# A change to a kernel

A Trainium2 kernel in raw Bass. Each change is traced through the code before it is run; then its result is given, and at the end why.

## The inputs

From the reference program:

~~~python
D_MODEL = 1024
BATCH = 1
SEQ = 256
DEPTH = 2
HEAD_DIM = 64
CONV_CH = 256
CONV_K = 31
SC_CH = 256
SC_K = 3
SWA_Q_HEADS = 4
SWA_KV_HEADS = 2
WINDOW = 128
BLOCK = 128
FOX_HEADS = 4
N_BUCKETS = 32
MAX_DISTANCE = 128
D_FF = 2816
N_BRANCH = 4
EPS = 1e-6
NEG_INF = -1e30
SWA_COLS = (SWA_Q_HEADS + 2 * SWA_KV_HEADS) * HEAD_DIM
FOX_COLS = 3 * FOX_HEADS * HEAD_DIM + FOX_HEADS
_SIZES = (CONV_CH, CONV_CH,
          SC_CH, SC_CH, SC_CH,
          SWA_Q_HEADS * HEAD_DIM, SWA_KV_HEADS * HEAD_DIM, SWA_KV_HEADS * HEAD_DIM,
          FOX_HEADS * HEAD_DIM, FOX_HEADS * HEAD_DIM, FOX_HEADS * HEAD_DIM, FOX_HEADS,
          N_BRANCH * D_MODEL)
SPLITS = tuple(int(s) for s in np.cumsum(_SIZES)[:-1])
IN_COLS = int(sum(_SIZES))
DEPTH_2 = 4
N_MIXERS = 3
MEM_LEN = 256
DA_HEADS = 8
DA_QK_DIM = 64
DA_V_DIM = 2 * DA_QK_DIM
Q_BLOCK = 128
REL_BUCKETS = 32
REL_MAX_DIST = 128
HG_EXPAND = 128
HG_HEADS = D_MODEL // HG_EXPAND
HG_V_DIM = D_MODEL // HG_HEADS
def setup_inputs(seed=0):
    out = dict(first_inputs(seed))
    for name, value in second_inputs(seed + 1).items():
        if name != "x":
            out[name + "_2"] = value
    return out
def setup_inputs(seed=0):
    import zlib
    import numpy as np
    out = dict(_drawn_inputs(seed))
    spreads = {}
    factors = {'conf_ln_b': 3.394,
     'swa_q_norm': 5.982,
     'swa_k_norm': 6.171,
     'swa_sink': 3.17,
     'fox_q_norm': 4.54,
     'fox_k_norm': 4.076,
     'norm_cross_2': 8.0,
     'norm_ffn_2': 3.164,
     'norm_mem_2': 8.0,
     'norm_final_2': 2.804,
     'da_lk1_2': 4.837,
     'da_lk2_2': 8.0,
     'da_subln_2': 4.53,
     'hg_lower_bounds_2': 6.729,
     'hg_onorm_2': 7.809,
     'sg_vnorm_2': 8.0}
    for name, (base, spread) in spreads.items():
        noise = np.random.default_rng([zlib.crc32(name.encode()), seed]).standard_normal(out[name].shape)
        drawn = base * np.exp(spread * noise) if base else spread * noise
        out[name] = __import__('jax').numpy.asarray(drawn.astype(out[name].dtype))
    for name, factor in factors.items():
        out[name] = (out[name] * factor).astype(out[name].dtype)
    return out
~~~

## The kernel

This version passes the check below. Parts that the changes do not touch are left out, as marked.

~~~python
import math
import numpy as np
import concourse.bass as bass
from concourse import mybir
F32 = mybir.dt.float32
F32R = mybir.dt.float32r
I32 = mybir.dt.int32
ALU = mybir.AluOpType
ACT = mybir.ActivationFunctionType
AX = mybir.AxisListType
P = 128
T = 256
TB = T // P
D = 1024
KD = D // P
DFF = 2816
FP = DFF // 256
UW = 2048
RING = 5
# ... lines 20 to 22 left out
CK, SK = 31, 3
NB = 32
PERIOD = 384
EPS = 1e-6
NEG = -1e30
# ... lines 28 to 34 left out
UNITS = L1 * (2 * 3 * FP + 34) + sum({"diff": 16, "hgrn": 20, "sgu": 12}[m] + 16 + 3 * FP for m in MIXERS)
# ... lines 36 to 53 left out
PCOL, NPAR = param_columns()
# ... lines 55 to 57 left out
def shape_constants():
# ... lines 59 to 82 left out
    for n, last in enumerate((128, 256)):
        row = np.where((dist >= 0) & (dist < last), bucket, NB)
        hot[row, n * PERIOD + np.arange(PERIOD)] = 1.0
    return c, hot
def build(nc, w_units, params_d, consts_d, hot_d, rel_d, x_d, mem_d, ws_d, bs_d, out_d,
          table_d, units=UNITS, stop_after=None):
# ... lines 89 to 95 left out
    raw = sb("raw", RING * UW)
    wl = sb("wl", RING * UW, F32R, offset=at[0] - 4 * RING * UW)
    wh = sb("wh", RING * UW, F32R)
    x = sb("x", KD * T)
    acts_at = at[0]
    ah = sb("ah", KD * T, F32R)
    al = sb("al", KD * T, F32R)
# ... lines 103 to 105 left out
    par = sb("par", NPAR)
# ... lines 107 to 117 left out
    def w(name, first, width, dt=F32):
# ... lines 119 to 124 left out
    sp = w("sp", 1088, 2 * (SK - 1 + T))
# ... lines 126 to 160 left out
    onehot = w("onehot", 10480, 2 * PERIOD)
    rel = w("rel", 11248, 16)
    trow = w("trow", 11264, 2 * PERIOD)
    def chunks(t, n=KD):
        return t[:, 0:n * T].rearrange("p (c t) -> p c t", c=n)
    def pcol(name, c=0, width=1, rows=P):
        first, size = PCOL[name]
        assert c + width <= size
        return par[0:rows, first + c:first + c + width]
    def ccol(name):
        first, size = CCOL[name]
        return con[:, first:first + size]
    ident = ccol("ident")
    G = [nc.alloc_psum_tensor(f"G{i}", [P, 512], F32) for i in range(4)]
    S = [nc.alloc_psum_tensor(f"S{i}", [P, 1024], F32) for i in range(2)]
    sem = {}
    def semaphore(name):
        sem[name] = nc.alloc_semaphore(name)
        return sem[name]
    raw_landed = [semaphore(f"raw_landed{i}") for i in range(RING)]
    high_ready = semaphore("high_ready")
# ... lines 182 to 187 stand in the diff
    memory_in = semaphore("memory_in")
    ones_ready = semaphore("ones_ready")
# ... lines 190 to 199 left out
    acts_ready = semaphore("acts_ready")
# ... lines 201 to 219 left out
    mixed_in = semaphore("mixed_in")
    vec_to_pe = semaphore("vec_to_pe")
    pe_to_vec = semaphore("pe_to_vec")
# ... lines 223 to 225 left out
    table_out = semaphore("table_out")
    bias_in = semaphore("bias_in")
    trow_ready = semaphore("trow_ready")
# ... lines 229 to 233 left out
    class Seen:
        def __init__(self):
            self.taken, self.given, self.last = {}, {}, None
        def next(self, s, k=1):
            self.taken[s.name] = self.taken.get(s.name, 0) + k
            return self.taken[s.name]
        def one(self, s):
            self.given[s.name] = self.given.get(s.name, 0) + 1
            self.last = s
            return 1
        def sofar(self, s):
            return self.given[s.name]
        def latest(self):
            return self.last, self.given[self.last.name]
# ... lines 248 to 262 left out
    def groups_cross():
        return [dict(nk=T, turn=range(4)) for g in range(2)]
# ... lines 265 to 278 stand in the diff
                    sp.wait_ge(unit_done, RING * i + (j + 1 - RING))
                    sp.dma_start(raw[:, j * UW:(j + 1) * UW], w_units[i * RING + j, :, :])\
                        .then_inc(raw_landed[j], 16)
            for c2 in range(KD // 2):
                sp.wait_ge(result, c2 + 1)
                sp.dma_start(out_d[:, 512 * c2:512 * (c2 + 1)], full[:, 512 * c2:512 * (c2 + 1)])\
                    .then_inc(stored, 16)
            sp.wait_ge(stored, 16 * (KD // 2))
        @block.gpsimd
        def _(pool):
            def low(n, j):
                pool.wait_ge(high_ready, n + 1)
# ... lines 291 to 297 stand in the diff
        def _(pe):
            c = Seen()
            unit = [0]
            gbank, sbank = [0], [0]
            expect = {}
            gfree, sfree = {}, {}
            def bank(ring, nxt, free, by, signals=1):
# ... lines 305 to 308 left out
                expect[by.name] = expect.get(by.name, 0) + signals
                free[k] = (by, expect[by.name])
                return ring[k % len(ring)]
            def g_bank(by):
                return bank(G, gbank, gfree, by)
            def s_bank(by, signals=1):
                return bank(S, sbank, sfree, by, signals)
            def g_bank_until(by, count):
                k = gbank[0]
                gbank[0] += 1
                if k - len(G) in gfree:
                    pe.wait_ge(*gfree[k - len(G)])
                gfree[k] = (by, count)
                return G[k % len(G)]
            def wcut(t, j, first, width):
                return t[:, j * UW + first:j * UW + first + width]
# ... lines 325 to 330 left out
            def features(out, j, xh, xl, fcs=2, col=256):
                for fc in range(fcs):
                    for k in range(KD):
                        parts = [(wcut(wh, j, k * 256 + fc * P, P), wcut(wl, j, k * 256 + fc * P, P),
# ... lines 335 to 344 stand in the diff
                        ins = product(out[:, fc * 256:fc * 256 + T], parts, k == 0 and fc == 0, k == KD - 1,
                                      skip_group_check=True)
                return ins
            def tokens_by_input(out, j, xh, xl, acts):
                for k in range(KD):
                    if k % 2 == 0:
                        pe.wait_ge(acts, c.next(acts))
                    for tb in range(TB):
                        a = k * T + tb * P
                        parts = [(xh[:, a:a + P], xl[:, a:a + P], wcut(wh, j, k * 256, 256), wcut(wl, j, k * 256, 256))]
# ... lines 355 to 357 left out
            def tokens(out, j, xh, xl, first=0, width=256, base=0):
                for tb in range(TB):
                    parts = [(xh[:, k * T + tb * P:k * T + tb * P + P], xl[:, k * T + tb * P:k * T + tb * P + P],
                              wcut(wh, j, k * 256 + first, width), wcut(wl, j, k * 256 + first, width))
# ... lines 362 to 364 left out
            def projection(count, by, xh, xl, acts=None, kind="features"):
                for u in range(count):
                    j = unit[0] % RING
                    out = g_bank(by)
                    pe.wait_ge(low_ready, unit[0] + 1)
                    first = acts if u == 0 else None
                    if kind == "features" and first is not None:
                        ins = features_by_input(out, j, xh, xl, first)
                    elif kind == "features":
                        ins = features(out, j, xh, xl)
                    elif first is not None:
                        ins = tokens_by_input(out, j, xh, xl, first)
                    else:
                        ins = tokens(out, j, xh, xl)
# ... lines 379 to 388 left out
            def keep_warm(n):
                k = gbank[0]
                if k - len(G) in gfree:
                    pe.wait_ge(*gfree[k - len(G)])
                for _ in range(n):
                    pe.matmul(G[k % len(G)][:, 0:P], ones[:, 0:P], ones[:, 0:P], start=True, stop=True)
# ... lines 395 to 411 left out
            def ffn(memory=False):
                n0 = unit[0]
                s0, v0 = expect.get("silu_ready", 0), c.taken.get("gated_ready", 0)
                g0 = gbank[0]
# ... lines 416 to 424 stand in the diff
                for u in range(2 * FP):
                    if u < 4:
                        free = gfree.get(g0 + u - 4)
                    else:
                        free = (silu_ready, s0 + u // 2 - 1) if u % 2 == 0 else (gated_ready, v0 + u // 2 - 1)
# ... lines 430 to 435 stand in the diff
                unit[0] += 2 * FP
                gbank[0] += 2 * FP
                expect["silu_ready"] = s0 + FP
                for k in range(4):
                    u = 2 * FP - 4 + k
# ... lines 441 to 446 stand in the diff
                    pe.wait_ge(gated_ready, u + (r0 + 1))
                    pe.wait_ge(low_ready, n + 1)
                    for kt in range(2):
                        for dc in range(KD):
                            out = y[dc // 4][:, (dc % 4) * T:(dc % 4 + 1) * T]
                            parts = [(wcut(wh, j, kt * D + dc * P, P), wcut(wl, j, kt * D + dc * P, P),
                                      gh[:, src + kt * T:src + kt * T + T],
                                      gl[:, src + kt * T:src + kt * T + T])]
                            ins = product(out, parts, first and kt == 0 and dc % 2 == 0,
                                          last and kt == 1, skip_group_check=True)
                    ins.then_inc(unit_done, 1)
                for u in range(FP - 2):
                    down((n1 + u) % RING, u, n1 + u, u * 512, u == 0, False)
                pe.wait_ge(gated_ready, r0 + FP)
                pe.wait_ge(low_ready, n1 + FP)
                for pair in range(KD // 2):
                    for u in (FP - 2, FP - 1):
                        j = (n1 + u) % RING
                        for dc in (2 * pair, 2 * pair + 1):
                            out = y[dc // 4][:, (dc % 4) * T:(dc % 4 + 1) * T]
                            parts = [(wcut(wh, j, kt * D + dc * P, P), wcut(wl, j, kt * D + dc * P, P),
# ... lines 468 to 503 left out
            def head_norm(src):
# ... lines 505 to 513 left out
                for half in range(2):
                    out = s_bank(copied)
                    for k in range(4):
                        hot = ident[0:KD, 4 * half + k:4 * half + k + 1].to_broadcast([KD, P])
                        ins = pe.matmul(out[:, k * T:(k + 1) * T], hot, root[0:KD, 0:T], start=True, stop=True)
                    ins.then_inc(pe_to_vec, 1)
# ... lines 520 to 528 left out
            def mix1(l):
                projection(1, copied, ah, al, acts_ready)
                projection(1, act_out, ah, al)
# ... lines 532 to 534 left out
                for k in range(KD):
                    ins = pe.matmul(out[0:4, 0:T], sp[:, 4 * k:4 * k + 4], x[:, k * T:(k + 1) * T],
                                    start=k == 0, stop=k == KD - 1)
                ins.then_inc(pe_to_vec, 1)
                projection(4, copied, ah, al)
                keys, both = g_bank(copied), g_bank(copied)
                pe.wait_ge(low_ready, unit[0] + 1)
                j = unit[0] % RING
                features(keys, j, ah, al, fcs=1)
                tokens(both, j, ah, al).then_inc(unit_done, 1)
# ... lines 545 to 547 left out
                def branch_part(k):
# ... lines 549 to 553 left out
                    pe.wait_ge(low_ready, unit[0] + 1)
                    j = unit[0] % RING
                    pe.wait_ge(acts_ready, c.next(acts_ready))
# ... lines 557 to 577 left out
                for first, last in ((0, 4), (4, 7)):
# ... lines 579 to 584 left out
                    ins.then_inc(pe_to_vec, 1)
# ... lines 586 to 629 left out
            def diff(i):
# ... lines 631 to 679 left out
                pe.matmul(out[:, 0:2], ones[0:HD, 0:P], small[0:HD, 16:18], start=True, stop=True)\
                    .then_inc(pe_to_vec, 1)
                projection(2, copied, ah, al)
                projection(2, copied, ah, al, kind="tokens")
                for p in range(4):
# ... lines 685 to 697 left out
                    if p < 2:
                        projection(1, copied, ah, al)
# ... lines 700 to 702 left out
                projection(4, x_ready, oh, ol, acts_ready)
            def hgrn(i):
                projection(2, copied, ah, al, acts_ready)
                row_sums()
                projection(2, copied, ah, al)
                projection(4, act_out, ah, al)
                projection(4, mem_copied, mh, ml)
                projection(4, copied, ah, al, kind="tokens")
                projection(4, act_out, ah, al)
# ... lines 712 to 717 left out
                ins.then_inc(pe_to_vec, 1)
                keep_warm(WARM["gating"])
                for _ in LEVELS:
                    pe.wait_ge(vec_to_pe, c.next(vec_to_pe))
                    for half in range(2):
# ... lines 723 to 727 left out
                        ins.then_inc(pe_to_vec, 1)
                    keep_warm(WARM["level"])
                pe.wait_ge(vec_to_pe, c.next(vec_to_pe))
                for half in range(2):
# ... lines 732 to 742 left out
                    ins.then_inc(pe_to_vec, 1)
                head_norm(he)
                projection(4, x_ready, hoh, hol, acts_ready)
            def sgu(i):
                projection(2, act_out, ah, al, acts_ready, kind="tokens")
                row_sums()
                projection(2, act_out, ah, al, kind="tokens")
                projection(4, act_out, ah, al)
                projection(2, mem_copied, mh, ml)
                pe.wait_ge(vec_to_pe, c.next(vec_to_pe))
                for n in range(2):
# ... lines 754 to 757 left out
                    ins.then_inc(pe_to_vec, 1)
                projection(2, mem_copied, mh, ml)
                projection(4, x_ready, soh, sol, acts_ready)
            def cross(i):
                projection(2, copied, ah, al, acts_ready)
                row_sums()
                projection(2, copied, ah, al)
# ... lines 765 to 786 left out
                cuts = c.taken[acts_ready.name]
                for half in range(2):
                    for g in range(2):
                        if half == 0:
                            pe.wait_ge(turned_in, c.next(turned_in, TB))
                        out = g_bank(mixed_in) if g == 0 else g_bank_until(acts_ready, cuts + 2 * half + 2)
                        for n in range(4):
                            f = 4 * half + n
                            ins = pv(out[:, n * P:(n + 1) * P],
                                     lambda b: vc[:, b * D + f * P:b * D + (f + 1) * P],
# ... lines 797 to 810 stand in the diff
                if kind != "ffn" and not consts[0]:
                    pe.wait_ge(consts_in, 16)
# ... lines 813 to 817 left out
        def _(act):
            c = Seen()
            unit = [0]
# ... lines 821 to 827 stand in the diff
            def s_next():
                sbank[0] += 1
                return S[(sbank[0] - 1) % len(S)]
            def high(n, j, turn):
                act.wait_ge(raw_landed[j], 16 * turn + 16)
                act.activation(wh[:, j * UW:(j + 1) * UW], raw[:, j * UW:(j + 1) * UW], ACT.Copy)\
                    .then_inc(high_ready, 1)
            def step(k=1):
                for _ in range(k):
# ... lines 837 to 839 left out
                    elif n < units:
                        high(n, n % RING, n // RING)
# ... lines 842 to 852 left out
            def first_high(n):
                act.wait_ge(raw_landed[n], 16)
                act.activation(wh[:, n * UW:(n + 1) * UW], raw[:, n * UW:(n + 1) * UW], ACT.Copy)\
                    .then_inc(high_ready, 1)
            def cut_input(gain):
                if inputs_read[0]:
                    act.wait_ge(unit_done, inputs_read[0])
                for k in range(KD // 2):
                    act.wait_ge(x_ready, c.next(x_ready))
                    for q in (2 * k, 2 * k + 1):
# ... lines 863 to 874 stand in the diff
                    act.activation(to, x[:, k * 512:(k + 1) * 512], ACT.Square)\
                        .then_inc(input_squared, c.one(input_squared))
                if not unit[0]:
                    for n in range(2, LEAD):
                        first_high(n)
                if unit[0] + LEAD < units:
                    high(unit[0] + LEAD, (unit[0] + LEAD) % RING, (unit[0] + LEAD) // RING)
# ... lines 882 to 901 left out
            def cut(dst=ah, pairs=range(KD // 2), src=full):
                for k in pairs:
                    act.wait_ge(full_ready, c.next(full_ready))
                    act.activation(dst[:, k * 512:(k + 1) * 512], src[:, k * 512:(k + 1) * 512],
                                          ACT.Copy).then_inc(acts_high, c.one(acts_high))
# ... lines 907 to 917 left out
            def passed(count):
                step(count)
                gbank[0] += count
            def copy_memory(n, u, values=False):
                act.wait_ge(unit_done, n + 1)
                bank = g_next()
                if values:
                    to = vc[:, :].rearrange("p (b n) -> p b n", b=2)[:, :, u * 256:(u + 1) * 256]
                    ins = act.activation(to, bank[:, :].rearrange("p (b n) -> p b n", b=2), ACT.Copy)
                else:
                    ins = act.activation(kc[:, u * 512:(u + 1) * 512], bank[:, :], ACT.Copy)
# ... lines 929 to 932 left out
            def out_units():
                owed[0] = KD // 2
                gbank[0] += KD // 2
            def ffn(gain, memory=False):
                cut_input(gain)
                if memory:
                    act.dma_start(memx[:, :], mem_d).then_inc(memory_in, 16)
# ... lines 940 to 947 stand in the diff
                    if u:
                        high(n + LEAD, (n0 + u + LEAD) % RING, turn_a)
                    act.wait_ge(scaled, p + (m0 + 1))
                    if wait:
                        act.wait_ge(gated, p + (v0 - 1))
                    s = (u // 2) % 2
# ... lines 954 to 959 stand in the diff
                    if memory and u == 8:
                        act.wait_ge(memory_in, 16)
# ... lines 962 to 971 left out
                gbank[0] += 2 * FP
                c.next(gated, FP)
                c.next(scaled, FP)
                sbank[0] += 2
# ... lines 976 to 978 left out
            def exps(groups, sink=None, scale=1.0):
                def exp(g):
# ... lines 981 to 990 left out
                        ins = act.activation(small[:, half + 12:half + 16], small[:, half + 12:half + 16],
                                             ACT.Exp)
# ... lines 993 to 999 stand in the diff
                    act.dma_start(to[:, h * T:(h + 1) * T], rows[:, 0:T]).then_inc(bias_in, 16)
            def mix1(l):
# ... lines 1002 to 1006 left out
                short = S[sbank[0] % len(S)][:, 512:1024]
# ... lines 1008 to 1017 left out
                act.activation(bh[:, 512:1024], short, ACT.Copy).then_inc(acts_high, c.one(acts_high))
# ... lines 1019 to 1022 left out
                gbank[0] += 1
# ... lines 1024 to 1030 left out
                def branch_part(k):
                    step()
                    if PARTS[k % 5] == "out":
                        sbank[0] += 2
# ... lines 1035 to 1039 left out
                def cut_gated(u):
                    act.wait_ge(full_ready, c.next(full_ready))
                    act.activation(bh[:, u * 512:(u + 1) * 512], gates[12 + u][:, :], ACT.Copy)\
# ... lines 1043 to 1045 left out
                sbank[0] += 1
# ... lines 1047 to 1051 left out
                sbank[0] += 2
                branch_part(4)
                shaped = S[sbank[0] % len(S)][:, 512:1024]
# ... lines 1055 to 1061 left out
                act.activation(bh[:, 0:512], shaped, ACT.Copy).then_inc(acts_high, c.one(acts_high))
# ... lines 1063 to 1069 left out
                for g, spec in enumerate(groups_mix1()):
# ... lines 1071 to 1073 left out
                    gbank[0] += spec["nk"] // P + 1
# ... lines 1075 to 1142 left out
            def cross(i):
# ... lines 1144 to 1153 left out
                gbank[0] += 2 * TB
                oh3 = chunks(oh)
                for half in range(2):
                    for g in range(2):
                        bank = g_next()
                        act.wait_ge(heads_out, c.next(heads_out))
                        act.activation(oh3[:, 4 * half:4 * half + 4, g * P:(g + 1) * P],
                                       bank[:, :].rearrange("p (c t) -> p c t", c=4), ACT.Copy)\
                            .then_inc(acts_high, c.one(acts_high))
                out_units()
            def hgrn(i):
# ... lines 1165 to 1190 left out
                sbank[0] += 1
# ... lines 1192 to 1197 left out
                sbank[0] += 2 * len(LEVELS) + 2
# ... lines 1199 to 1203 left out
                sbank[0] += 2
# ... lines 1205 to 1207 left out
            def sgu(i):
                cut_input(f"norm_mix{i}")
                act.dma_start(swt[:, :], ws_d).then_inc(bias_in, 16)
                act.dma_start(sbs[:, :], bs_d.to_broadcast([P, 1024])).then_inc(bias_in, 16)
# ... lines 1212 to 1233 left out
                sbank[0] += 2
                step(2)
                inputs_read[0] = unit[0]
                cut(soh)
# ... lines 1238 to 1261 stand in the diff
            def s_next():
                sbank[0] += 1
                return S[(sbank[0] - 1) % len(S)]
            def step(k=1):
                unit[0] += k
            def bc(ap, n):
                return ap.unsqueeze(2).to_broadcast([ap.shape[0], ap.shape[1], n])
            flag = small[:, 92:93]
            def low(k, src, dsth, dstl):
                dve.wait_ge(acts_high, c.next(acts_high))
                dve.tensor_tensor(dstl[:, k * 512:(k + 1) * 512], src[:, k * 512:(k + 1) * 512],
                                     dsth[:, k * 512:(k + 1) * 512].bitcast(F32), ALU.subtract)\
                    .then_inc(acts_ready, c.one(acts_ready))
# ... lines 1275 to 1293 left out
            def norm(src, gain, dsth=ah, dstl=al, dst=full):
                reciprocal_root(1.0 / D)
                for k in range(KD // 2):
# ... lines 1297 to 1301 left out
                        ins.then_inc(s, c.one(s))
                    dve.wait_ge(*c.latest())
# ... lines 1304 to 1309 stand in the diff
                    for q in (2 * k, 2 * k + 1):
                        ins = dve.scalar_tensor_tensor(al[:, q * T:(q + 1) * T], x[:, q * T:(q + 1) * T],
                                                       pcol(gain, q), ah[:, q * T:(q + 1) * T].bitcast(F32),
                                                       ALU.mult, ALU.subtract)
                    ins.then_inc(acts_ready, c.one(acts_ready))
                for k in range(KD // 2):
# ... lines 1316 to 1322 stand in the diff
                    dve.wait_ge(input_squared, c.next(input_squared))
                    last = k == KD // 2 - 1
                    s = added if last else vec_step
                    dve.tensor_tensor(full[:, 0:512] if last else total, total, full[:, k * 512:(k + 1) * 512],
# ... lines 1327 to 1344 left out
            along = rr[:, 0:T].unsqueeze(1).to_broadcast([P, 2, T])
            def per_token(n):
                return rr[:, T:T + TB].unsqueeze(2).to_broadcast([P, TB, n])
# ... lines 1348 to 1353 left out
            def lows(src=full, dsth=ah, dstl=al):
                for k in range(KD // 2):
                    low(k, src, dsth, dstl)
# ... lines 1357 to 1368 left out
            def passed(count):
                step(count)
                gbank[0] += count
            def residual_units():
                def one(u):
                    step()
                    dve.wait_ge(unit_done, unit[0])
                    xs = x[:, u * 512:(u + 1) * 512]
                    dve.tensor_tensor(xs, g_next()[:, :], xs, ALU.add).then_inc(x_ready, c.one(x_ready))
                update[0] = one
            def first_input(k):
                dve.wait_ge(x_in[k], 16)
# ... lines 1381 to 1402 left out
            def ffn(gain, factor, memory=False):
                r0, s0, v0 = (c.given.get("gated_ready", 0), c.taken.get("silu_ready", 0),
# ... lines 1405 to 1415 stand in the diff
                    s = (u // 2) % 2
                    sg = full[:, s * 512:(s + 1) * 512]
                    gate, value = G[(g0 + u - 1) % 4][:, :], G[(g0 + u) % 4][:, :]
# ... lines 1419 to 1427 left out
                    dve.tensor_copy(to_h, value).then_inc(gated_high, 1)
                    dve.wait_ge(gated_high, p + (h0 + 1))
# ... lines 1430 to 1435 stand in the diff
                        lows(memn, mh, ml)
                for s, k in ((gated_ready, r0), (gated, v0), (gated_high, h0), (scaled, m0), (up_scaled, w0)):
# ... lines 1438 to 1440 left out
                gbank[0] += 2 * FP
                y, done = [s_next(), s_next()], unit[0]
                def one(k):
                    if k < KD // 2 - 1:
                        dve.wait_ge(columns_done, c.next(columns_done))
                    else:
                        dve.wait_ge(unit_done, done)
                    xs = x[:, k * 512:(k + 1) * 512]
                    dve.scalar_tensor_tensor(xs, y[k // 2][:, (k % 2) * 512:(k % 2 + 1) * 512], factor, xs,
                                                ALU.mult, ALU.add).then_inc(x_ready, c.one(x_ready))
# ... lines 1451 to 1524 left out
            def mix1(l):
                cut_input(f"mix_norm{l}")
                dve.tensor_tensor(sp[:, 0:4 * KD].rearrange("p (k h) -> p k h", h=4),
# ... lines 1528 to 1543 left out
                dve.wait_ge(pe_to_vec, c.next(pe_to_vec))
# ... lines 1545 to 1587 left out
                def low_of(src, u):
                    dve.wait_ge(acts_high, c.next(acts_high))
                    dve.tensor_tensor(bl[:, u * 512:(u + 1) * 512], src,
                                      bh[:, u * 512:(u + 1) * 512].bitcast(F32), ALU.subtract)\
                        .then_inc(acts_ready, c.one(acts_ready))
# ... lines 1593 to 1645 left out
                def low_gated(u):
                    low_of(gates[12 + u], u)
                    dve.wait_ge(acts_ready, c.sofar(acts_ready))
# ... lines 1649 to 1651 left out
                dve.wait_ge(pe_to_vec, c.next(pe_to_vec))
# ... lines 1653 to 1655 left out
                for k in range(2):
                    a = acc[:, k * T:(k + 1) * T]
                    s = copied if k else vec_step
                    dve.tensor_tensor(a, a, mean, ALU.subtract).then_inc(s, c.one(s))
# ... lines 1660 to 1667 left out
                for first, last in ((0, 4), (4, 7)):
                    dve.wait_ge(pe_to_vec, c.next(pe_to_vec))
# ... lines 1670 to 1713 left out
                def between(g):
                    for k in range(*BETWEEN[g]):
                        if k == 6:
                            low_of(shaped, 0)
                            dve.wait_ge(acts_ready, c.sofar(acts_ready))
# ... lines 1719 to 1757 left out
            def diff(i):
# ... lines 1759 to 1794 left out
                dve.wait_ge(pe_to_vec, c.next(pe_to_vec))
# ... lines 1796 to 1799 left out
                dve.scalar_tensor_tensor(small[:, 80:81], lam[:, 1:2], -init, small[:, 18:19],
                                         ALU.add, ALU.subtract).then_inc(copied, c.one(copied))
# ... lines 1802 to 1835 left out
                def cut_heads(p):
                    bank = g_next()
                    dve.wait_ge(acts_high, c.next(acts_high))
                    dve.scalar_tensor_tensor(ol[:, p * 512:(p + 1) * 512], bank[:, :], small[:, 81:82],
                                             oh[:, p * 512:(p + 1) * 512].bitcast(F32), ALU.mult, ALU.subtract)\
                        .then_inc(acts_ready, c.one(acts_ready))
# ... lines 1842 to 1887 left out
            def head_norm(chunk, dsth, dstl):
                head_roots(KD, P)
                for half in range(2):
                    dve.wait_ge(pe_to_vec, c.next(pe_to_vec))
# ... lines 1892 to 1898 left out
            def cross(i):
# ... lines 1900 to 1914 left out
                for half in range(2):
                    for g in range(2):
                        b3 = g_next()[:, :].rearrange("p (c t) -> p c t", c=4)
                        dve.wait_ge(acts_high, c.next(acts_high))
                        pieces = ((0, 4, mixed_in),) if g == 0 else ((0, 2, acts_ready), (2, 4, acts_ready))
# ... lines 1920 to 1926 left out
            def hgrn(i):
# ... lines 1928 to 1950 left out
                dve.tensor_tensor(lb, lb, e4[:, :, 0], ALU.subtract).then_inc(vec_step, c.one(vec_step))
# ... lines 1952 to 2032 left out
                dve.wait_ge(pe_to_vec, c.next(pe_to_vec))
# ... lines 2034 to 2037 left out
                for k, lv in enumerate(LEVELS):
# ... lines 2039 to 2046 left out
                    for half in range(2):
                        dve.wait_ge(pe_to_vec, c.next(pe_to_vec))
                        mask = masks[:, k * P:(k + 1) * P].unsqueeze(1).to_broadcast([P, 8, P])
# ... lines 2050 to 2054 left out
                for half in range(2):
                    dve.wait_ge(pe_to_vec, c.next(pe_to_vec))
# ... lines 2057 to 2068 left out
            def sgu(i):
# ... lines 2070 to 2075 left out
                dve.tensor_tensor(w3, w3, ccol("tril").unsqueeze(1).to_broadcast([P, 8, P]), ALU.mult)\
# ... lines 2077 to 2089 left out
                for n in range(2):
                    dve.wait_ge(pe_to_vec, c.next(pe_to_vec))
# ... lines 2092 to 2121 left out
            dve.wait_ge(ones_ready, c.sofar(ones_ready))
            dve.wait_ge(par_in, 16)
            consts = [False]
# ... lines 2125 to 2131 stand in the diff
                 "cross": lambda: cross(l)}[kind]()
            for k in range(KD // 2):
# ... lines 2134 to 2140 left out
def column_unit(a):
    return a.reshape(KD, P, 256).transpose(1, 0, 2).reshape(P, UW)
def row_unit(a):
    return a.reshape(2, P, D).transpose(1, 0, 2).reshape(P, UW)
# ... lines 2145 to 2183 left out
def parameters(v):
    out = np.zeros((P, NPAR), np.float32)
    def put(name, a):
        first, width = PCOL[name]
# ... lines 2188 to 2217 left out
def layout(v):
    consts, hot = shape_constants()
    rel = np.full((NB + 1, 12), NEG, np.float32)
    rel[0:NB, 0:4] = v["rel_bias"]
    rel[0:NB, 4:12] = v["rel_bias_2"].T
    ws = v["sg_w_s_2"][0].transpose(2, 0, 1).reshape(P, 8 * P)
    arrays = {"w_units": weight_units(v), "params": parameters(v), "consts": consts, "hot": hot,
              "rel": rel, "x_in": feature_major(v["x"][0]), "mem_in": feature_major(v["mem_2"][0]),
# ... lines 2226 to 2241 left out
~~~

## The check

Each version is built for the chip and then run in the instruction-level simulator with its race detector on. The run must end, and the outputs must be finite and agree with the reference within bounds. A version can fail by a data race, a semaphore race, a deadlock, NaN or inf, wrong values, a read of memory that it has not written, or a refusal by the build. The simulator fills memory that was never written with NaN and refuses most reads of bytes that still belong to an earlier tile.

## Change 1, to the kernel above

~~~diff
--- before.py
+++ after.py
@@ -182,6 +182,10 @@
     low_ready = semaphore("low_ready")
     unit_done = semaphore("unit_done")
     x_in = [semaphore(f"x_in{k}") for k in range(KD // 2)]
+    first_landed = [semaphore(f"first_landed_{k}") for k in range(KD // 2 - 1)]
+    par_rest = semaphore("par_rest")
+    first_high_ready = semaphore("first_high_ready")
+    first_low_ready = semaphore("first_low_ready")
     par_in = semaphore("par_in")
     tables_in = semaphore("tables_in")
     consts_in = semaphore("consts_in")
@@ -265,14 +269,18 @@
     with nc.Block() as block:
         @block.sync
         def _(sp):
-            sp.dma_start(par[:, :], params_d).then_inc(par_in, 16)
+            sp.dma_start(par[:, 0:KD], params_d[:, 0:KD]).then_inc(par_in, 16)
             for k in range(KD // 2):
-                sp.dma_start(x[:, k * 512:(k + 1) * 512], x_d[:, k * 512:(k + 1) * 512]).then_inc(x_in[k], 16)
-            sp.dma_start(raw[:, 0:UW], w_units[0, :, :]).then_inc(raw_landed[0], 16)
-            sp.dma_start(onehot[0:NB + 1, :], hot_d).then_inc(tables_in, 16)
-            sp.dma_start(rel[0:NB + 1, 0:12], rel_d).then_inc(tables_in, 16)
+                cols = slice(k * 512, (k + 1) * 512)
+                sp.dma_start(x[:, cols], x_d[:, cols]).then_inc(x_in[k], 16)
+                sp.dma_start(raw[:, cols], w_units[0, :, cols])\
+                    .then_inc(raw_landed[0] if k == KD // 2 - 1 else first_landed[k], 16)
             for n in range(1, RING):
                 sp.dma_start(raw[:, n * UW:(n + 1) * UW], w_units[n, :, :]).then_inc(raw_landed[n], 16)
+                if n == 1:
+                    sp.dma_start(onehot[0:NB + 1, :], hot_d).then_inc(tables_in, 16)
+                    sp.dma_start(rel[0:NB + 1, 0:12], rel_d).then_inc(tables_in, 16)
+            sp.dma_start(par[:, KD:NPAR], params_d[:, KD:NPAR]).then_inc(par_rest, 16)
             sp.dma_start(con[:, :], consts_d).then_inc(consts_in, 16)
             with sp.Fori(1, units // RING) as i:
                 for j in range(RING):
@@ -291,7 +299,10 @@
                 pool.tensor_tensor(wl[:, j * UW:(j + 1) * UW], raw[:, j * UW:(j + 1) * UW],
                                    wh[:, j * UW:(j + 1) * UW].bitcast(F32), ALU.subtract)\
                     .then_inc(low_ready, 1)
-            with pool.Fori(0, units // RING) as i:
+            pool.wait_ge(low_ready, 2)
+            for j in range(2, RING):
+                low(j, j)
+            with pool.Fori(1, units // RING) as i:
                 for j in range(RING):
                     low(RING * i + j, j)
         @block.tensor
@@ -335,10 +346,12 @@
                                   xh[:, k * T:(k + 1) * T], xl[:, k * T:(k + 1) * T])]
                         ins = product(out[:, fc * col:fc * col + T], parts, k == 0, k == KD - 1)
                 return ins
-            def features_by_input(out, j, xh, xl, acts):
+            def features_by_input(out, j, xh, xl, acts, pieces=False):
                 for k in range(KD):
                     if k % 2 == 0:
                         pe.wait_ge(acts, c.next(acts))
+                    if k % 2 == 0 and pieces:
+                        pe.wait_ge(*((low_ready, 1) if k == KD - 2 else (first_low_ready, k // 2 + 1)))
                     for fc in range(2):
                         parts = [(wcut(wh, j, k * 256 + fc * P, P), wcut(wl, j, k * 256 + fc * P, P),
                                   xh[:, k * T:(k + 1) * T], xl[:, k * T:(k + 1) * T])]
@@ -416,9 +429,10 @@
                 def unit_of(j, u, n, free):
                     if free is not None:
                         pe.wait_ge(*free)
-                    pe.wait_ge(low_ready, n + 1)
+                    if n:
+                        pe.wait_ge(low_ready, n + 1)
                     if u == 0:
-                        ins = features_by_input(G[g0 % 4], n0 % RING, ah, al, acts_ready)
+                        ins = features_by_input(G[g0 % 4], n0 % RING, ah, al, acts_ready, pieces=n == 0)
                     else:
                         ins = features(G[(g0 + j) % 4], (n0 + j) % RING, ah, al)
                     ins.then_inc(unit_done, 1)
@@ -430,6 +444,8 @@
                     unit_of(u, u, n0 + u, free)
                     if u == 1:
                         row_sums()
+                    if n0 == 0 and u == 2:
+                        bias_tables()
                     if memory and u == 13:
                         norm_sums(memn)
                         c.next(acts_ready, KD // 2)
@@ -441,6 +457,8 @@
                     gfree[gbank[0] - 4 + k] = ((silu_ready, s0 + u // 2 + 1) if u % 2 == 0
                                                else (gated_ready, v0 + u // 2 + 1))
                 n1 = unit[0]
+                if not n0:
+                    pe.wait_ge(trow_ready, 2)
                 y = [s_bank(x_ready, 2), s_bank(x_ready, 2)]
                 r0 = c.taken.get("gated_ready", 0)
                 def down(j, u, n, src, first, last):
@@ -797,14 +815,13 @@
                                      pt2[:, g * 1024:(g + 1) * 1024], f // 2, T)
                         ins.then_inc(heads_out, 1)
                 projection(4, x_ready, oh, ol, acts_ready)
-            pe.wait_ge(tables_in, 2 * 16)
-            for n in range(2):
-                ins = pe.matmul(G[n][0:12, 0:PERIOD], rel[0:NB + 1, 0:12],
-                                onehot[0:NB + 1, n * PERIOD:(n + 1) * PERIOD], start=True, stop=True)
-            ins.then_inc(pe_to_vec, 1)
-            gbank[0] = 2
+            def bias_tables():
+                pe.wait_ge(tables_in, 2 * 16)
+                for n in range(2):
+                    ins = pe.matmul(S[1][0:12, n * 512:n * 512 + PERIOD], rel[0:NB + 1, 0:12],
+                                    onehot[0:NB + 1, n * PERIOD:(n + 1) * PERIOD], start=True, stop=True)
+                ins.then_inc(pe_to_vec, 1)
             expect[x_ready.name] = KD // 2
-            gfree[0] = gfree[1] = (trow_ready, 2)
             pe.wait_ge(ones_ready, 3)
             consts = [False]
             for kind, blk, l, which in stages:
@@ -821,7 +838,7 @@
             early = [0]
             inputs_read = [0]
             owed = [0]
-            gbank, sbank = [2], [0]
+            gbank, sbank = [0], [0]
             def g_next():
                 gbank[0] += 1
                 return G[(gbank[0] - 1) % len(G)]
@@ -863,12 +880,17 @@
                         ins = act.activation(ah[:, q * T:(q + 1) * T], x[:, q * T:(q + 1) * T], ACT.Copy,
                                              scale=pcol(gain, q))
                     ins.then_inc(acts_high, c.one(acts_high))
+                    if not unit[0]:
+                        cols = slice(k * 512, (k + 1) * 512)
+                        last = k == KD // 2 - 1
+                        act.wait_ge(*((raw_landed[0], 16) if last else (first_landed[k], 16)))
+                        act.activation(wh[:, cols], raw[:, cols], ACT.Copy)\
+                            .then_inc(high_ready if last else first_high_ready, 1)
                     if owed[0] and owed[0] >= KD // 2 - k:
                         owed[0] -= 1
                         step()
                 first_sum = S[sbank[0] % len(S)]
                 if not unit[0]:
-                    first_high(0)
                     first_high(1)
                 for k in range(KD // 2):
                     to = full[:, k * 512:(k + 1) * 512] if k else first_sum[:, 512:1024]
@@ -940,8 +962,6 @@
                 n0, v0, m0 = unit[0], c.taken.get("gated", 0), c.taken.get("scaled", 0)
                 input_root()
                 warm(ACT.Silu)
-                if not n0:
-                    send_tables()
                 early[0] = 0
                 g0 = gbank[0]
                 def pair(u, p, n, turn_a, turn_b, wait):
@@ -954,6 +974,8 @@
                     act.activation(full[:, s * 512:(s + 1) * 512], G[(g0 + u) % 4][:, :], ACT.Silu)\
                         .then_inc(silu_ready, 1)
                     high(n + LEAD + 1, (n0 + u + LEAD + 1) % RING, turn_b)
+                    if not n0:
+                        send_tables(p)
                 for u in range(0, 2 * FP, 2):
                     n = n0 + u
                     pair(u, u // 2, n, (n + LEAD) // RING, (n + LEAD + 1) // RING, u >= 4)
@@ -993,7 +1015,7 @@
                     ins.then_inc(exp_ready, c.one(exp_ready))
                 return exp
             def load_bias(to, heads, first):
-                act.wait_ge(table_out, 2 * 16)
+                act.wait_ge(table_out, 12 * 16)
                 for h in range(heads):
                     rows = table_d[first + h, :, :].rearrange("a b -> (a b)")
                     rows = rows[P - 1:P - 1 + P * (PERIOD - 1)].rearrange("(q n) -> q n", q=P)
@@ -1238,24 +1260,27 @@
                 copy_memory(unit[0] - 2, 2)
                 copy_memory(unit[0] - 1, 3)
                 out_units()
-            def send_tables():
-                act.wait_ge(trow_ready, 2)
-                for n, heads, first in ((0, 4, 0), (1, 8, 4)):
-                    act.dma_start(table_d[first:first + heads, :, :],
-                                  trow[first:first + heads, n * PERIOD:(n + 1) * PERIOD]
-                                  .unsqueeze(1).to_broadcast([heads, P, PERIOD])).then_inc(table_out, 16)
+            def send_tables(p):
+                if p == 1:
+                    act.wait_ge(trow_ready, 2)
+                heads = {10: (10, 11)}.get(p, (p - 1,)) if p else ()
+                for head in heads:
+                    n = 0 if head < 4 else 1
+                    act.dma_start(table_d[head:head + 1, :, :],
+                                  trow[head:head + 1, n * PERIOD:(n + 1) * PERIOD]
+                                  .unsqueeze(1).to_broadcast([1, P, PERIOD])).then_inc(table_out, 16)
             act.wait_ge(ones_ready, 3)
             act.wait_ge(par_in, 16)
             for kind, blk, l, which in stages:
                 {"ffn": lambda: ffn(ffn_params(blk, l, which)[0], before_memory(blk, l, which)), "mix1": lambda: mix1(l), "diff": lambda: diff(l),
                  "hgrn": lambda: hgrn(l), "sgu": lambda: sgu(l), "cross": lambda: cross(l)}[kind]()
             norm(x, None)
-            act.wait_ge(table_out, 2 * 16)
+            act.wait_ge(table_out, 12 * 16)
         @block.vector
         def _(dve):
             c = Seen()
             unit = [0]
-            gbank, sbank = [2], [0]
+            gbank, sbank = [0], [0]
             def g_next():
                 gbank[0] += 1
                 return G[(gbank[0] - 1) % len(G)]
@@ -1304,6 +1329,12 @@
                     if k:
                         low(k - 1, dst, dsth, dstl)
                 low(KD // 2 - 1, dst, dsth, dstl)
+            def first_low(k):
+                cols = slice(k * 512, (k + 1) * 512)
+                last = k == KD // 2 - 1
+                dve.wait_ge(*((high_ready, 1) if last else (first_high_ready, k + 1)))
+                dve.tensor_tensor(wl[:, cols], raw[:, cols], wh[:, cols].bitcast(F32), ALU.subtract)\
+                    .then_inc(low_ready if last else first_low_ready, 1)
             def cut_input(gain):
                 def low_part(k):
                     dve.wait_ge(acts_high, c.next(acts_high))
@@ -1316,7 +1347,14 @@
                     update[0](k)
                     if k:
                         low_part(k - 1)
+                        if not unit[0]:
+                            first_low(k - 1)
                 low_part(KD // 2 - 1)
+                if not unit[0]:
+                    first_low(KD // 2 - 1)
+                    dve.wait_ge(high_ready, 2)
+                    dve.tensor_tensor(wl[:, UW:2 * UW], raw[:, UW:2 * UW], wh[:, UW:2 * UW].bitcast(F32),
+                                      ALU.subtract).then_inc(low_ready, 1)
                 total = S[sbank[0] % len(S)][:, 512:1024]
                 dve.wait_ge(input_squared, c.next(input_squared))
                 for k in range(1, KD // 2):
@@ -1405,11 +1443,6 @@
                               c.given.get("gated", 0))
                 h0, m0, w0 = (c.given.get(s, 0) for s in ("gated_high", "scaled", "up_scaled"))
                 cut_input(gain)
-                if not unit[0]:
-                    dve.wait_ge(pe_to_vec, c.next(pe_to_vec))
-                    for n in range(2):
-                        dve.tensor_copy(trow[0:12, n * PERIOD:(n + 1) * PERIOD], G[n][0:12, 0:PERIOD])\
-                            .then_inc(trow_ready, c.one(trow_ready))
                 input_root()
                 n0, g0 = unit[0], gbank[0]
                 def pair(u, p, n, at_p):
@@ -1430,6 +1463,11 @@
                     dve.tensor_tensor(to_l, value, to_h.bitcast(F32), ALU.subtract).then_inc(gated_ready, 1)
                 for p in range(FP):
                     pair(2 * p + 1, p, n0 + 2 * p + 1, 512 * p)
+                    if not n0 and p == 0:
+                        dve.wait_ge(pe_to_vec, c.next(pe_to_vec))
+                        for n in range(2):
+                            dve.tensor_copy(trow[0:12, n * PERIOD:(n + 1) * PERIOD], S[1][0:12, n * 512:n * 512 + PERIOD])\
+                                .then_inc(trow_ready, c.one(trow_ready))
                     if memory and p == 7:
                         scale_memory()
                     if memory and p == 9:
@@ -2125,7 +2163,8 @@
             for kind, blk, l, which in stages:
                 if kind != "ffn" and not consts[0]:
                     dve.wait_ge(consts_in, 16)
-                    dve.wait_ge(table_out, 2 * 16)
+                    dve.wait_ge(table_out, 12 * 16)
+                    dve.wait_ge(par_rest, 16)
                     consts[0] = True
                 {"ffn": lambda: ffn(*ffn_params(blk, l, which), before_memory(blk, l, which)), "mix1": lambda: mix1(l),
                  "diff": lambda: diff(l), "hgrn": lambda: hgrn(l), "sgu": lambda: sgu(l),
~~~

### Trace

1. The diff, hunk by hunk.
   - Semaphores: `first_landed` (3), `par_rest`, `first_high_ready` and `first_low_ready` are added.
   - SP queue: `par` is split at column KD=8. Unit 0 arrives in four 512-column pieces. The table loads follow unit 1. `par_rest` is added.
   - Pool: units 0 and 1 are dropped; `low(2..4)` runs after `low_ready >= 2`, and the loop starts at 1.
   - PE: `features_by_input` gains piecewise waits. `bias_tables` moves from G[0], G[1] to S[1] and runs at u == 2. A wait on `trow_ready` stands before `y`.
   - ACT: unit 0's high parts are made in pieces, `gbank` starts at 0, and `send_tables(p)` issues one DMA per head.
   - DVE: `first_low` and the low part of unit 1 are added, `gbank` starts at 0, and the `trow` copies follow p == 0.
   - Waits on `table_out` go from 2*16 to 12*16, and `par_rest` is waited on DVE.

2. Does ACT read `par` beyond column 8 without waiting for `par_rest`? DVE waits for `par_rest` before the first non-ffn stage. The residual of the first ffn is applied by `update[0](k)` inside the next stage's `cut_input`, and each step of it increments `x_ready`. ACT's `cut_input` does `act.wait_ge(x_ready, c.next(x_ready))` before it reads `pcol(gain, q)`, so ACT is ordered behind DVE's wait. Whether the first gain occupies columns 0 to 7 depends on `param_columns`, which is left out.

3. Unit 0 pieces. ACT at k = 0, 1, 2 waits for `first_landed[k]`, writes `wh[:, 512k:512k+512]` and increments `first_high_ready` to 1, 2, 3. At k = 3 it waits for `raw_landed[0] >= 16` and takes `high_ready` to 1. DVE `first_low(k)` waits for `first_high_ready >= k+1`, or for `high_ready >= 1` when k = 3. It raises `first_low_ready` to 1, 2, 3 and then `low_ready` to 1. PE at k = 0, 2, 4 waits for 1, 2, 3, and at k = 6 for `low_ready` 1. The weight cut for k begins at column 256k, so each 512-column piece covers k and k+1. This matches.

4. Can two engines' increments of `low_ready` be confused? DVE gives 1 and 2. Pool's first increment comes after `pool.wait_ge(low_ready, 2)` and gives 3. The increments are ordered. `low(2, 2)` waits for `high_ready >= 3`, after `first_high(1)` and `first_high(2)`. The loop from 1 continues with units 5 onward. SP refills slot 0 after `unit_done >= 1`. PE finished that unit after the low parts were waited for, so DVE's reads of `raw` precede the refill.

5. Does ACT block DVE in the new `cut_input`? DVE issues `update[0](k)`, then `low_part(k-1)`, then `first_low(k-1)`. ACT at k-1 needs only `x_ready` k and landed input. `high_ready >= 2` comes from `first_high(1)`, which needs only `raw_landed[1]`. There is no cycle.

6. PSUM for the tables. `S[1][0:12, n*512:n*512+384]` gives 384 fp32 columns in each of two 2 KiB banks, so each matmul stays in one bank as the Trainium skill's PSUM page requires. With `sbank` 0, the first sums use S[0]. DVE waits for `pe_to_vec` before reading S[1]. PE waits for `trow_ready >= 2` before taking `y = [S[1], S[0]]`. PE writes, DVE reads and PE rewrites are ordered.

7. Can `bias_tables` at u == 2 stall? PE needs `low_ready >= 3` and `tables_in >= 32`. Both come without DVE's pair 0. u = 2 is below 4 and `gfree` has no earlier entry, so no bank wait applies. DVE's pair 0 needs units 0 and 1, which PE has already issued. DVE's next `pe_to_vec` wait is then met. ACT at p = 1 waits for `trow_ready >= 2`, which follows DVE's pair 0. It progresses.

8. Work area: `onehot` is at 10480 to 11248, `rel` up to 11264, `trow` at 11264 to 12032. The placement of `gh` and `gl` is left out. If they fill 0 to 11264, with 11*512 = 5632 columns each, `onehot` would be overwritten only around p = 9 and 10. That is after DVE has waited for PE's table matmuls at p = 0. `trow` lies beyond them.

9. Does `send_tables` issue twelve DMAs? FP = 2816 // 256 = 11. The loop `for u in range(0, 2 * FP, 2)` calls `pair(u, u // 2, ...)` with p = 0 to 10, and `pair` calls `send_tables(p)` once each time.
   - p = 0: `heads` is `()`, no DMA.
   - p = 1: `.get(1, (0,))` gives head 0; `table_out` will reach 16.
   - p = 4: head 3, n = 0; 64.
   - p = 5: head 4, n = 1; 80.
   - p = 9: `(p - 1,)` gives head 8; nine DMAs, 144.
   - p = 10: the dictionary gives `(10, 11)`; two DMAs, 176.
   Head 9 is sent at no p. Eleven DMAs give 11*16 = 176.

10. Could another call supply the missing 16? The printed issue sites of `table_out` are the one `dma_start` in `send_tables`. Its call is guarded by `if not n0`, and n0 is 0 only for the first ffn. The replaced version had two DMAs in that function and waits of 2*16 everywhere, so its count was complete without any hidden increment. The new waits ask for 12*16 = 192. By the Trainium skill's DMA page, each DMA contributes its full 16 and no more here, so the value stops at 176.

11. Who waits? DVE, at the first stage with `kind != "ffn"`, executes `dve.wait_ge(table_out, 12 * 16)` before calling `mix1`. It stops there. The first ffn's residual, held in `update[0]`, is never applied, so `x_ready` does not advance. ACT's `cut_input` for the next stage waits on `x_ready`. PE then waits on `acts_ready`, and SP stops on `unit_done`. `load_bias` also demands 192, so row 9 of `table_d`, which is never written, is never read.

12. Weighing. The new piece handoffs, the S[1] reuse and the parameter split close on printed waits, apart from the hidden parameter column order. The missing head is certain on every schedule: 176 increments against a wait for 192, at the entry to the first mixer. No race was found before it. The forecast is a hang at DVE's wait on `table_out`.

Verdict before the run: it deadlocks (chance of passing: 2 in 100).

### Result

The version deadlocked.

~~~text
DeadlockException: Deadlock detected!
simulate(): machine quiescent with 53 timeline(s) still parked — deadlock:
  core 0 I-1903: parked on SemWait { wait: SyncWait { sync_type: semaphore, id: 133, ant_name: Some("acts_ready"), wait_mode: sem_ge_imm, wait_value: Some(5), wait_reg: None }, receive_overhead_ns: 29 }
  core 0 I-1921: parked on Devic
~~~

## Trying a fix

Steps 9 to 11 found it: head 9 is never sent, so `table_out` ends at 176 below 192. The message's `acts_ready` wait for 5 is PE's at the first mixer. The repair adds head 9 at p = 10, keeping twelve DMAs. The message is cut after I-1921.

~~~diff
--- before.py
+++ after.py
@@ -1264,5 +1264,5 @@
                 if p == 1:
                     act.wait_ge(trow_ready, 2)
-                heads = {10: (10, 11)}.get(p, (p - 1,)) if p else ()
+                heads = {10: (9, 10, 11)}.get(p, (p - 1,)) if p else ()
                 for head in heads:
                     n = 0 if head < 4 else 1
~~~

Pairs 1 to 9 send heads 0 to 8 and pair 10 sends 9, 10 and 11: twelve DMAs, 192 increments, so every wait on `table_out` can be met and all twelve rows are written. The remaining risk is a fault that the hang hid, such as an early read of `par` beyond column 8 or an overlap of `trow` with left-out tiles. The printed waits and offsets make that unlikely. Chance of passing: 91 in 100.

The patched version passed the check.

The run confirms the diagnosis and the patched version as a whole; the patched version was not run on a chip. The printed part of the deadlock message does not show the wait on `table_out`; the count of 176 against 192 and the passing patch point to it. The patch cures the fault: row 9 of `table_d` is now written, and no wait is lowered or added. It gives up no part of the change, though three table DMAs rather than two are issued at p = 10. No hunk of the change was tested alone, and the printed code shows no other fault to mend.

## Why change 1 failed

A wait for at least a count can end only if the code issues that many increments. Each DMA here adds 16 on completion, by its `.then_inc(table_out, 16)` and the Trainium skill's DMA page. Before the change, two DMAs covered all twelve heads and every wait asked for `2 * 16`, so count and coverage agreed. A chip would hang at the same wait (not run).

The trace in hindsight. The forecast of the trace was right. Steps 9, 10 and 11 hold and decide the case: the count, the absence of another source, and the stall from DVE to PE. The patched version keeps the piece handoffs, the split parameters, the S[1] reuse and the work area, and the check found no fault there. Step 2 left the column order of `param_columns` open, and step 8 assumed the placement of `gh` and `gl`; both rest on left-out lines.

To carry over. When a change alters how many increments a semaphore gets, as when a few DMAs are split into one per head and issued from a loop through a lookup with a default, list what every trip issues and compare the total increments with every wait on that semaphore. A special case that sends the last two heads can leave a gap just before them.
